# A change to a kernel

A Trainium2 kernel in raw Bass. Each change is traced through the code before it is run; then its result is given, and at the end why.

## The inputs

From the reference program:

~~~python
D_MODEL = 1024
BATCH = 1
SEQ = 256
DEPTH = 2
GRID_W = 64
CTX_LEN = 256
NORM_EPS = 1e-6
RW_HEAD_DIM = 64
RW_DIM = D_MODEL // 2
RW_HEADS = RW_DIM // RW_HEAD_DIM
RW_LORA_W = 32
RW_LORA_A = 32
RW_LORA_G = 96
RW_GN_EPS = 64e-5
RW_COLS = 3 * RW_DIM + 2 * RW_LORA_W + 2 * RW_LORA_A + RW_LORA_G
RW_SPLITS = (RW_DIM, 2 * RW_DIM, 3 * RW_DIM, 3 * RW_DIM + 2 * RW_LORA_W, 3 * RW_DIM + 2 * RW_LORA_W + 2 * RW_LORA_A)
MB_HEAD_DIM = 64
MB_DIM = D_MODEL // 2
MB_HEADS = MB_DIM // MB_HEAD_DIM
MB_GROUPS = 2
MB_STATE = 128
MB_CONV = 5
MB_CHUNK = 128
MB_XBC = MB_DIM + 2 * MB_GROUPS * MB_STATE
MB_COLS = MB_DIM + MB_XBC + 2 * MB_HEADS
MB_SPLITS = (MB_DIM, MB_DIM + MB_XBC)
MIX_IN = RW_COLS + MB_COLS
MIX_OUT = RW_DIM + MB_DIM
NA_HEAD_DIM = 64
NA_HEADS = D_MODEL // NA_HEAD_DIM
NA_KH = 8
NA_KW = 16
NA_QB = 16
NA_KB = 32
D_FF = 2816
N_EXPERTS = 8
TOP_K = 2
CONV_WIDTH = 3
D_CONV = 512
N_DIFF_HEADS = 4
DIFF_QK_DIM = 64
DIFF_V_DIM = 128
N_FOURIER_GROUPS = 8
def setup_inputs(seed=0):
    out = dict(first_inputs(seed))
    for name, value in second_inputs(seed + 1).items():
        if name != "x":
            out[name + "_2"] = value
    return out
def setup_inputs(seed=0):
    import zlib
    import numpy as np
    out = dict(_drawn_inputs(seed))
    spreads = {}
    factors = {'rw_w_up': 5.039,
     'rw_k_k': 2.896,
     'rw_k_a': 2.956,
     'rw_gn_w': 5.097,
     'rw_gn_b': 19.76,
     'mb_conv_b': 4.258,
     'mb_d': 4.603,
     'mb_norm_w': 2.811,
     'na_rpb': 27.257,
     'moe_router_b': 17.977,
     'ctx_2': 3.707,
     'ada_b_2': 5.807,
     'lambda_qk_2': 8.0,
     'subln_g_2': 8.0}
    for name, (base, spread) in spreads.items():
        noise = np.random.default_rng([zlib.crc32(name.encode()), seed]).standard_normal(out[name].shape)
        drawn = base * np.exp(spread * noise) if base else spread * noise
        out[name] = jnp.asarray(drawn.astype(out[name].dtype))
    for name, factor in factors.items():
        out[name] = (out[name] * factor).astype(out[name].dtype)
    return out
~~~

## The kernel

This version passes the check below. Parts that the changes do not touch are left out, as marked.

~~~python
import math
from contextlib import ExitStack
import numpy as np
import concourse.bass as bass
from concourse import mybir
F32 = mybir.dt.float32
ALU = mybir.AluOpType
ACT = mybir.ActivationFunctionType
AX = mybir.AxisListType
P = 128
D = 1024
KT = D // P
TC = 256
TL = 256
T = TC + TL
NCH = T // P
CTX, LAT = slice(0, TC), slice(TC, T)
# ... lines 18 to 20 left out
HD = 64
# ... lines 22 to 25 left out
FF = 2816
FT = FF // P
# ... lines 28 to 33 left out
DECAY = math.exp(-0.5)
CAP, GROUPS_OF = 96, 3
EXTRA = 5
MRING, MCOLS, PART = 14, 1408, 352
DOWN = [(p, c) for p in range(2) for c in range(PART // 32)]
ITEMS = 32 + len(DOWN)
def uses(i):
    return len(range(i % MRING, ITEMS, MRING))
RING = 6
# ... lines 43 to 53 stand in the diff
assert len(GROUP_OF) == ADA * len(LATER) and len(GROUPS) == 1 + FT + KT
CHUNKS, SUMS = 4, 8
COLUMNS = [("b_ada", 96), ("ada_b_2", 96), ("norm_mix", 16), ("norm_ffn", 16), ("norm_final", 8),
           ("c", 8), ("c_ctx", 8), ("c_2", 8), ("c_ctx_2", 8), ("rw_a0", 8), ("rw_k_k", 4),
           ("rw_k_a", 4), ("rw_r_k", 8), ("rw_gn_w", 4), ("rw_gn_b", 4), ("mb_conv_w", 40),
           ("mb_conv_b", 8), ("mb_norm_w", 4), ("mu_prev", 13), ("mu_next", 13), ("ln_g_2", 32),
           ("ln_b_2", 32), ("conv_w_2", 12), ("subln_g_2", 1)]
ROWS = [("mb_dt_bias", 16), ("mb_a_log", 16), ("mb_d", 8), ("moe_router_b", 8), ("lambda_qk_2", 256)]
def offsets(parts):
# ... lines 63 to 83 left out
def constants():
# ... lines 85 to 88 left out
    c["mean"] = np.full((P, P), 1.0 / D)
# ... lines 90 to 92 left out
    c["head"] = i // HD == t // HD
    c["heads"] = i % 32 == 16 * (t // HD)
# ... lines 95 to 105 left out
    n = np.arange(TL)
    ang = 2 * np.pi * ((n[:, None] * n[None, :]) % TL) / TL
    norm = 1 / math.sqrt(TL * P)
    c["dft_c"] = (norm * np.cos(ang)).reshape(2, P, TL).transpose(1, 0, 2).reshape(P, 512)
    c["dft_s"] = (-norm * np.sin(ang)).reshape(2, P, TL).transpose(1, 0, 2).reshape(P, 512)
# ... lines 111 to 129 left out
    return np.ascontiguousarray(
        np.concatenate([np.asarray(c[n], np.float32) for n, _ in CONSTS], 1))
def plan_slots(w):
    slots, first = [], {}
    def add(name, source, k0, kt, cols):
        first[name] = len(slots)
# ... lines 136 to 173 left out
    def did(self, engine, *names):
        self.count[engine] = self.count.get(engine, 0) + 1
        for name in names:
            assert (engine, name) not in self.values, (engine, name)
            self.values[engine, name] = self.count[engine]
        return 1
    def at(self, engine, name):
        return 1 if self.known is None else self.known[engine, name]
# ... lines 182 to 188 left out
def build(nc, w, out, counts, stop="end"):
    did, at, now = counts.did, counts.at, counts.now
    PE, AC, VE, GP = "tensor", "scalar", "vector", "gpsimd"
    PEM, ACM, VEM = "tensor, experts", "scalar, experts", "vector, experts"
    slots, first = plan_slots(w)
    with ExitStack() as ctx:
# ... lines 195 to 199 left out
        def cut(t, start, *dims):
            n = int(np.prod(dims))
            ap = t[:, start:start + n]
            if len(dims) == 2:
                ap = ap.rearrange("p (a b) -> p a b", a=dims[0])
            if len(dims) == 3:
                ap = ap.rearrange("p (a b c) -> p a b c", a=dims[0], b=dims[1])
            if len(dims) == 4:
                ap = ap.rearrange("p (a b c d) -> p a b c d", a=dims[0], b=dims[1], c=dims[2])
            return ap
        consts, cols, rows = sb("consts", NCONST), sb("cols", NCOL), sb("rows", NROW)
        h_t, a_t, mix_t = sb("h", KT * T), sb("a", KT * T), sb("mix", KT * T)
        hT, aT, mix = (cut(t, 0, KT, T) for t in (h_t, a_t, mix_t))
        ring_t = sb("ring", RING * SLOT)
        csil = cut(sb("csil", 32), 0, 2, KT, 2)
        mods = cut(sb("mods", 384), 0, 192, 2)
        gs = cut(sb("gs", 128), 0, 8, KT, 2)
        tmpA, tmpB = sb("tmpA", T), sb("tmpB", T)
        small = sb("small", 800)
        arena = sb("arena", 15872)
        bank = [ctx.enter_context(nc.psum_tensor(f"bank{b}", [P, 512], F32))[:, :] for b in range(8)]
# ... lines 221 to 234 left out
        pe_done, act_done, vec_done = sem("pe_done"), sem("act_done"), sem("vec_done")
        pool_done = sem("pool_done")
# ... lines 237 to 247 left out
        def slot(s):
            kt, width, _ = slots[s]
# ... lines 250 to 294 left out
        of = {"ym": arena, "lora": arena, "w0": arena, "k": arena, "v": arena, "h": h_t, "mix": mix_t}
        of.update({f"ring {i}": ring_t for i in range(1, 6)})
        def take(where, *dims):
# ... lines 298 to 300 left out
            return cut(of[where], start, *dims)
        ex = [take("ym", 2, 258) for _ in range(2)]
# ... lines 303 to 320 left out
        G = cut(arena, 0, FT, T)
        sg = [tmpA, tmpB]
        chunk = [cut(arena, FT * T + 1024 * i, 4, 256) for i in range(CHUNKS)]
        sums = [cut(mix_t, 512 * ((i + 4) % SUMS), 2, 256) for i in range(SUMS)]
        later_rows = arena[:, 15360:15872]
        ROWS_BANK, TURNED_BANK = 6, 7
        q1 = cut(arena, 0, KT, TL)
        k1 = cut(mix_t, 0, KT, T)
        v1 = cut(arena, 2048, NCH, D)
        rb = cut(arena, 6144, 16, 6 * GRID_W)
        prt = [arena[:, 12288 + T * i:12288 + T * i + T] for i in range(7)] + [tmpA]
        pr = [prt[0:2], prt[2:4]]
        pt = [[cut(t, 0, NCH, P) for t in prt[i:i + 2]] for i in (4, 6)]
        negmax, esum, rsum = (cut(small, 32 * i, 16, 2) for i in range(3))
        rspread, o1 = a_t[:, 0:256], cut(a_t, 2048, KT, TL)
# ... lines 336 to 347 left out
        lg, gates, ge, rank, chosen = (cut(small, 16 * i, 2, NE) for i in range(5))
        cmp_, cm2 = cut(small, 80, 2, NE, NE), cut(small, 208, 2, NE, NE)
        mx, sm = small[:, 336:338], small[:, 338:340]
        place = cut(small, 340, 2, NE)
        over, order = small[:, 356:372], small[:, 372:388]
        posb, gateb = cut(small, 388, 2, 14), cut(small, 416, 2, 14)
        which, w_pick, info = cut(small, 444, EXTRA, 16), cut(small, 524, EXTRA, 16), small[:, 604:620]
        place_past = cut(small, 620, 2, 2, NE)
        gb = cut(arena, 0, 4, TL)
        gc = cut(arena, 1024, 4, TL)
        vp = cut(arena, 2048, 4, TL + 2)
        q2, k2 = cut(arena, 3080, 4, TL), cut(arena, 4104, 4, T)
# ... lines 360 to 364 left out
        neg2, sum2, rec2 = (cut(small, 300 + 16 * i, 8, 2) for i in range(3))
        ratio2, ss2, scale2 = (small[:, 348 + 8 * i:356 + 8 * i] for i in range(3))
        rt = cut(arena, 12296, 2, TL)
        pd = cut(arena, 12808, 2, T)
        lamv = small[:, 0:8]
        lprod = cut(small, 16, 4, 64)
        G2 = cut(arena, 0, F2T, TL)
        fab = cut(arena, 0, 2, KT, 256)
        MODULATED = {0: (0, 0, 0), 1: (0, 0, 3), 2: (0, 1, 0), 3: (0, 1, 3), 5: (1, 0, 0),
                     7: (1, 0, 3), 9: (1, 1, 0), 11: (1, 1, 3), 13: (1, 0, 0)}
        GS = {0: 0, 1: 1, 2: 2, 3: 3, 5: 4, 7: 5, 9: 6, 11: 7, 13: 4}
        AFFINE = {6: 0, 8: 8, 10: 16, 12: 24}
        CENTRED = {st: hT if st == 13 else aT for st in (5, 6, 7, 8, 9, 10, 11, 12, 13)}
# ... lines 378 to 383 stand in the diff
        def _(sy):
            ada_src = w["w_ada"][0].rearrange("(k p) n -> p k n", p=P)
            sy.dma_start(cols, w["cols"]).then_inc(cols_in, 16)
            sy.dma_start(hT[:, :, CTX], w["ctxT"].rearrange("(k p) n -> p k n", p=P)).then_inc(h_in, 16)
            sy.dma_start(hT[:, :, LAT], w["xT"].rearrange("(k p) n -> p k n", p=P)).then_inc(h_in, 16)
            sy.dma_start(consts[:, 0:EARLY], w["consts"][:, 0:EARLY]).then_inc(consts_in, 16)
            for k in range(KT):
                sy.dma_start(ada_first[k], ada_src[:, k, 0:ADA_COLS]).then_inc(ada_in[k], 16)
# ... lines 392 to 398 left out
            def load(s):
# ... lines 400 to 402 left out
                else:
                    sy.wait_ge(pe_done, at(PE, ("slot", old)))
                sy.dma_start(slot(s), slots[s][2]).then_inc(w_full[s % RING], 16)
# ... lines 406 to 414 left out
            def tile_of(s):
                if first["ffn"] <= s < first["ffn2"]:
                    return 2 * ((s - first["ffn"]) // 2) + 1
                if s < first["mix_out"]:
                    return -2
                return FT + s - first["ffn2"] if first["ffn2"] <= s < first["qkv"] else -1
            chunks_in = 0
            s = 0
            while s < len(slots):
# ... lines 424 to 444 left out
                if s == first["ffn"]:
                    sy.wait_ge(pe_done, at(PE, ("y", 15)))
                    for sl, name in ((CTX, "ctxT"), (LAT, "xT")):
                        sy.dma_start(hT[:, :, sl], w[name].rearrange("(k p) n -> p k n", p=P)
# ... lines 449 to 458 left out
                if s == first["qkv"] + RING:
                    sy.wait_ge(pe_done, at(PE, ("ffn out", KT - 1)))
                    sy.wait_ge(vec_done, at(VE, ("chunk", 2 * len(GROUP_OF) - 1)))
                    sy.dma_start(rb.rearrange("p h n -> p (h n)"), w["bias"]).then_inc(bias_in, 16)
                if s == first["moe"]:
                    for old in range(s - RING, s):
                        sy.wait_ge(pe_done, at(PE, ("slot", old)))
# ... lines 466 to 506 left out
        def _(pe):
            mm = nc.tensor.matmul
            def full(s):
                pe.wait_ge(w_full[s % RING], filled(s))
                return slot(s)
# ... lines 512 to 518 left out
            def two_in(name, st, acc, last, b):
                pe.wait_ge(pool_done, at(GP, (name, st)))
# ... lines 521 to 545 left out
            def product(name, s0, n_slots, rhs, sl, banks, before, of=None, then=None):
                n = sl.stop - sl.start
                j = 0
                for s in range(s0, s0 + n_slots):
                    ws = full(s)
                    for t in range(2):
                        b = banks[j % len(banks)]
                        if j >= len(banks):
                            before(j - len(banks))
                        for k in range(KT):
                            if j == 0 and of is not None:
                                normed(of, k)
                            i = mm(bank[b][:, 0:n], ws[:, k, t * P:t * P + P], rhs[:, k, sl],
                                   start=(k == 0), stop=(k == KT - 1))
                        marks = [(name, j)] + ([("slot", s)] if t else [])
                        i.then_inc(pe_done, did(PE, *marks))
                        if then is not None and j:
                            then(j - 1)
                        j += 1
                if then is not None:
                    then(j - 1)
# ... lines 567 to 595 left out
            ws = full(first["zg"])
# ... lines 597 to 602 left out
            i.then_inc(pe_done, did(PE, ("zg", 0), ("slot", first["zg"])))
            full(first["zg"] + 1)
            full(first["dt"])
            for c in range(NCH):
# ... lines 607 to 609 left out
                i.then_inc(pe_done, did(PE, ("zg dt", c), *([("slot", first["zg"] + 1), ("slot", first["dt"])]
# ... lines 611 to 619 left out
            def rkv_tile(n, ks=range(KT)):
                s, m = first["rkv"] + n // 2, 96 if RKV[n] == 13 else P
                ws = full(s)
# ... lines 623 to 625 left out
                if k == KT - 1:
                    i.then_inc(pe_done, did(PE, ("rkv", n), *([("slot", s)] if n % 2 else [])))
# ... lines 628 to 663 left out
            for d in range(2):
                for step in range(NCH):
# ... lines 666 to 680 left out
                    pe.wait_ge(vec_done, at(VE, ("shift", u)))
# ... lines 682 to 686 left out
                    if u == 6:
                        pe.wait_ge(vec_done, at(VE, ("mods", 1)))
# ... lines 689 to 714 left out
            pe.wait_ge(vec_done, at(VE, "kk var"))
            ada_turned(2)
            pe.wait_ge(vec_done, at(VE, ("shift", 8)))
# ... lines 718 to 723 left out
            pe.wait_ge(vec_done, at(VE, ("mods", 2)))
            rkv_tile(11)
            def upwards(n):
# ... lines 727 to 734 left out
                for d in range(2):
                    ws, as_ = slice(32 * d, 32 * d + 32), slice(64 + 32 * d, 96 + 32 * d)
# ... lines 737 to 743 left out
            pe.wait_ge(vec_done, at(VE, ("shift", 9)))
# ... lines 745 to 748 left out
            pe.wait_ge(vec_done, at(VE, ("shift", 12)))
# ... lines 750 to 753 left out
            pe.wait_ge(vec_done, at(VE, ("shift", 13)))
# ... lines 755 to 761 left out
            for j in range(4):
                pe.wait_ge(act_done, at(AC, ("vt", j)))
                if j < 2:
                    pe.wait_ge(pool_done, at(GP, ("rk", j)))
# ... lines 766 to 836 left out
            for u, (d, c, pg) in enumerate(UNITS):
# ... lines 838 to 918 left out
                for jj in range(2):
                    for q in range(2):
                        i = mm(bank[5][:, P * jj + HD * q:P * jj + HD * q + HD],
                               bb[u % 2][:, 2 * q + jj, P:2 * P], us[:, jj, HD * q:HD * q + HD],
                               start=False, stop=True, skip_group_check=True)
                i.then_inc(pe_done, did(PE, ("y", u)))
            def mix_part(j, ks):
                sl = first["mix_out"] + j // 2
                ws = full(sl)
                for k in ks:
# ... lines 929 to 931 left out
                    i = mm(bank[MIX_BANKS[j % 5]], ws[:, k, j % 2 * P:j % 2 * P + P], src,
                           start=(k == 4), stop=(k == 3), skip_group_check=True)
                if ks[-1] == 3:
                    i.then_inc(pe_done, did(PE, ("mix out", j), *([("slot", sl)] if j % 2 else [])))
# ... lines 936 to 942 left out
            for j in range(KT):
                if j >= 5:
                    pe.wait_ge(vec_done, at(VE, ("mix res", j - 5)))
                    mix_part(j, (4, 5, 6, 7))
                mix_part(j, (0, 1, 2, 3))
            squares_two(1, slice(0, T))
            def sum_up(g):
                for q in QUADS_OF[g]:
                    of, m = q // 6, q % 6
                    if of and m == 0:
                        pe.wait_ge(act_done, at(AC, ("later rows", of - 1)))
# ... lines 954 to 959 left out
                    i.then_inc(pe_done, did(PE, ("summed", q)))
            def turn_later(g):
                if g in LAYER_AT:
                    of = LAYER_AT.index(g)
                    pe.wait_ge(act_done, at(AC, ("later rows", of)))
                    if of:
                        pe.wait_ge(vec_done, at(VE, ("later", of - 1)))
                    turned(("later", of), lambda m: later_rows[:, m * P:m * P + P], TURNED_BANK)
            for j in range(FT):
                for i_, kind in enumerate(("ffn1", "ffn3")):
                    s = first[kind, j // 2]
                    ws = full(s)
# ... lines 972 to 974 left out
                    for k in range(KT):
                        if j == 0 and i_ == 0:
                            normed(1, k)
                        i = mm(bank[2 * t + i_], ws[:, k, t * P:t * P + P], aT[:, k, :],
                               start=(k == 0), stop=(k == KT - 1))
                    i.then_inc(pe_done, did(PE, (kind, "tile", j), *([("slot", s)] if t else [])))
# ... lines 981 to 984 left out
            pe.wait_ge(vec_done, at(VE, ("gu", FT - 1)))
            for n in range(KT):
                s = first["ffn2"] + n
                ws = full(s)
                if n >= 4:
                    pe.wait_ge(vec_done, at(VE, ("ffn res", n - 4)))
                for k in range(FT):
                    i = mm(bank[2 + n % 4], ws[:, k, :], G[:, k, :], start=(k == 0), stop=(k == FT - 1))
                i.then_inc(pe_done, did(PE, ("ffn out", n), ("slot", s)))
                sum_up(FT + n)
# ... lines 995 to 1009 stand in the diff
                ws = full(s)
                for c in range(NCH):
                    if n >= 2:
                        pe.wait_ge(act_done, at(AC, ("v1", n - 2)))
                    for k in range(KT):
                        i = mm(bank[3 + n % 2][:, 0:256], aT[:, k, c * P:c * P + P], ws[:, k, :],
                               start=(k == 0), stop=(k == KT - 1))
                    i.then_inc(pe_done, did(PE, ("v1", n), *([("slot", s)] if c == 3 else [])))
                    n += 1
            pe.wait_ge(act_done, at(AC, ("v1", 15)))
            pe.wait_ge(act_done, at(AC, ("k1", 7)))
            def scores(u):
                j, qt = NA_UNITS[u]
                for q in range(2):
                    hp = slice(64 * q, 64 * q + 64)
                    if u >= 2:
                        pe.wait_ge(act_done, at(AC, ("exp1", u - 2, q)))
                    i = mm(bank[2 * (u % 2) + q], q1[hp, j, qt * P:qt * P + P], k1[hp, j, :],
# ... lines 1028 to 1035 left out
            def values(u):
# ... lines 1037 to 1041 left out
                for q in range(2):
                    i = mm(bank[7][HD * q:HD * q + HD, o:o + P], rsum[:, u, q:q + 1].broadcast_to([P, HD]), ident,
# ... lines 1044 to 1049 left out
                for m in range(NCH):
                    for q in range(2):
                        hd = 2 * j + q
                        i = mm(bank[6][HD * q:HD * q + HD, o:o + P], v1[:, m, hd * HD:hd * HD + HD],
# ... lines 1054 to 1065 left out
            pe.wait_ge(pool_done, at(GP, ("norm mean", 13)))
# ... lines 1067 to 1073 left out
            product("na out", first["na_out"], 4, o1, slice(0, TL), [4, 5],
                    lambda j: pe.wait_ge(vec_done, at(VE, ("na res", j))), then=beside)
# ... lines 1076 to 1080 left out
            ws = router_w
            for c in range(2):
                for k in range(KT):
                    if c == 0:
                        normed(3, k)
                    i = mm(bank[1][:, 8 * c:8 * c + 8], aT[:, k, TC + c * P:TC + c * P + P],
                           ws[:, k, :], start=(k == 0), stop=(k == KT - 1), skip_group_check=True)
# ... lines 1088 to 1128 left out
            def expert_block(e, mark):
# ... lines 1130 to 1140 left out
                for p in range(2):
                    for k in range(KT):
                        ws = [landed(16 * p + 2 * k + i) for i in range(2)]
# ... lines 1144 to 1161 left out
                for n, (p, c) in enumerate(DOWN):
                    ws = landed(32 + n)
# ... lines 1164 to 1204 left out
            def context_keys(j):
                ws = full(first["kv2"] + j // 2)
# ... lines 1207 to 1212 left out
            def context_values(c):
                for half in range(2):
                    ws = full(first["kv2"] + 2 + half)
# ... lines 1216 to 1235 left out
            for j in range(4):
                s = first["kv2"] + j // 2
                ws = full(s)
# ... lines 1239 to 1245 left out
                i.then_inc(pe_done, did(PE, ("k2", j), *([("slot", s)] if j % 2 else [])))
            for n in range(4):
                half, c = n // 2, 2 + n % 2
                s = first["kv2"] + 2 + half
                ws = full(s)
# ... lines 1251 to 1254 left out
                i.then_inc(pe_done, did(PE, ("v2", n), *([("slot", s)] if c == 3 else [])))
# ... lines 1256 to 1295 left out
            for i in range(2):
                pe.wait_ge(vec_done, at(VE, ("o2 scaled", i)))
# ... lines 1298 to 1306 left out
            def mlp(i, st):
# ... lines 1308 to 1311 left out
                product(("mlp1", i), first["mlp1", i], 16, aT, LAT, [2, 3],
                        lambda j: pe.wait_ge(vec_done, at(VE, ("relu2", i, j))), of=st)
                pe.wait_ge(vec_done, at(VE, ("relu2", i, F2T - 1)))
                for n in range(KT):
                    if n >= 2:
                        pe.wait_ge(vec_done, at(VE, (("mlp", i), n - 2)))
                    for half in range(2):
                        s = first["mlp2", i, n, half]
                        ws = full(s)
# ... lines 1321 to 1323 left out
                        j.then_inc(pe_done, did(PE, ("slot", s), *([(("mlp", i), n)] if half else [])))
# ... lines 1325 to 1359 left out
        def _(ac):
# ... lines 1361 to 1369 left out
            def root(st, sl):
                n = sl.stop - sl.start
                ac.wait_ge(vec_done, at(VE, ("var", st)))
                act(tmpB[:, 0:n], tmpA[:, 0:n], ACT.Sqrt).then_inc(act_done, did(AC, ("sqrt", st)))
# ... lines 1374 to 1377 left out
            def norm(st, sl):
                root(st, sl)
                if st == 0:
                    ac.wait_ge(pe_done, at(PE, ("ada", KT - 1)))
                    ada_rows_out(0)
                    ac.wait_ge(vec_done, at(VE, ("gs", 0)))
                apply(st, sl)
            def apply(st, sl):
                for k in range(KT):
                    ac.wait_ge(vec_done, at(VE, ("norm", st, k)))
                    for s in range(2):
                        if SEQS[s].start < sl.start or SEQS[s].stop > sl.stop:
                            continue
                        dst, bias = aT, 0.0
                        if st in MODULATED:
                            scale, bias = gs[:, GS[st], k, s:s + 1], mod(*MODULATED[st], k, s)
                        elif st in AFFINE:
                            dst = hT
                            scale = col("ln_g_2", AFFINE[st] + k)
                            bias = col("ln_b_2", AFFINE[st] + k)
                        else:
                            dst, scale = hT, col("norm_final", k)
                        src = hT if st == 13 else aT
                        act(dst[:, k, SEQS[s]], src[:, k, SEQS[s]], ACT.Identity, bias=bias,
                            scale=scale).then_inc(act_done, did(AC, ("norm", st, k, s)))
            def copy(name, dst, src, scale=1.0):
                act(dst, src, ACT.Copy, scale=scale).then_inc(act_done, did(AC, name))
# ... lines 1405 to 1431 left out
            act(flat, small[:, 0:64], ACT.Abs).then_inc(act_done, did(AC, "abs"))
            ac.wait_ge(act_done, now(AC))
            act(flat, flat, ACT.Exp, scale=-1.0).then_inc(act_done, did(AC, "exp abs"))
            ac.wait_ge(act_done, now(AC))
            act(flat, flat, ACT.Ln, bias=1.0).then_inc(act_done, did(AC, "ln"))
# ... lines 1437 to 1455 left out
            act(small[:, 256:320], small[:, 192:256], ACT.Exp).then_inc(act_done, did(AC, "ecs"))
            for u in range(8):
# ... lines 1458 to 1462 left out
                if 2 <= u < 6:
                    ac.wait_ge(vec_done, at(VE, ("shift", u)))
# ... lines 1465 to 1470 left out
            ac.wait_ge(vec_done, at(VE, "kk var"))
            act(kk_var, kk_var, ACT.Sqrt).then_inc(act_done, did(AC, "kk root"))
# ... lines 1473 to 1478 left out
            act(small[:, 424:432], small[:, 416:424], ACT.Sqrt).then_inc(act_done, did(AC, "rs_m"))
            def in_context(n):
# ... lines 1481 to 1484 left out
                for d in range(2):
                    ac.wait_ge(act_done, at(AC, ("ic", d, n)))
                    act(kd[d][:, n, :], ic[d][:, n, :], ACT.Identity, bias=less_ka[:, n:n + 1],
                        scale=col("rw_k_a", n)).then_inc(act_done, did(AC, ("kd 0", d, n)))
# ... lines 1489 to 1508 left out
            def decays(u):
                if u >= 2:
                    ac.wait_ge(vec_done, at(VE, ("state 1", u - 2)))
                for jj in range(2):
# ... lines 1513 to 1515 left out
                    act(ei[:, jj, :], bank[jj][:, 0:P], ACT.Exp, scale=-1.0
                        ).then_inc(act_done, did(AC, ("ei", u, jj)))
            def out_of(name, u, b, dst):
                ac.wait_ge(pe_done, at(PE, (name, u)))
                copy((name, u), dst, cut(bank[b], 0, 4, P))
            def power_out(name, u, i):
                for p in range(2):
                    ac.wait_ge(pe_done, at(PE, (name, u, p)))
                    copy((name, u, p), ED[i][:, p, 0:256], bank[POWER_BANK[p]][:, 0:256])
            def bridge_out(u, lv):
                for p in range(2):
                    ac.wait_ge(pe_done, at(PE, ("Z", u, lv, p)))
                    copy(("Z", u, lv, p), zt[:, 2 * p:2 * p + 2, :], cut(bank[POWER_BANK[p]], 0, 2, P))
# ... lines 1529 to 1531 left out
            for u in range(len(UNITS)):
# ... lines 1533 to 1541 left out
                copy(("xs", u), xs, cut(bank[0], 0, 2, P))
# ... lines 1543 to 1545 left out
                copy(("us", u), us, cut(bank[0], 0, 2, P))
                if not last:
                    power_out("E2", u + 1, 1)
            ac.wait_ge(vec_done, at(VE, "yr var"))
            act(small[:, 96:128], small[:, 64:96], ACT.Sqrt).then_inc(act_done, did(AC, "yr root"))
            for j in range(4):
                ac.wait_ge(pe_done, at(PE, ("yr turned", j)))
                act(mix[:, j, :], bank[5 + j % 2], ACT.Identity, scale=col("rw_gn_w", j),
                    bias=col("rw_gn_b", j)).then_inc(act_done, did(AC, ("gn", j)))
            def first_parts(ns):
                for n in ns:
                    ac.wait_ge(chunk_full[2 * n % CHUNKS], 16 * (2 * n // CHUNKS + 1))
                    if n >= SUMS:
                        ac.wait_ge(pe_done, at(PE, ("summed", (n - SUMS) // 4)))
                    for s in range(2):
                        copy(("first part", n, s), sums[n % SUMS][:, s, :], chunk[2 * n % CHUNKS][:, 0, :],
                             csil[:, LATER[n // ADA][0], 0, s:s + 1])
            for k in range(KT):
                ac.wait_ge(vec_done, at(VE, ("mix res", k)))
                square(1, slice(0, T), k)
                if k >= 4:
                    first_parts(EARLY_PAIRS[k - 4])
            norm(1, slice(0, T))
            first_parts(pairs_of(1))
            def later_rows_out(g):
                if g in LAYER_AT:
                    of = LAYER_AT.index(g)
                    if of:
                        ac.wait_ge(pe_done, at(PE, ("later", of - 1)))
                    ac.wait_ge(pe_done, at(PE, ("summed", 6 * of + 5)))
                    copy(("later rows", of), later_rows, bank[ROWS_BANK])
            for j in range(FT):
                ac.wait_ge(pe_done, at(PE, ("ffn1", "tile", j)))
                if j >= 2:
                    ac.wait_ge(vec_done, at(VE, ("gu", j - 2)))
                act(sg[j % 2], bank[2 * (j % 2)], ACT.Silu).then_inc(act_done, did(AC, ("sg", j)))
                later_rows_out(j)
                first_parts(pairs_of(j + 2))
            for k in range(KT):
                later_rows_out(FT + k)
                ac.wait_ge(vec_done, at(VE, ("ffn res", k)))
                square(2, slice(0, T), k)
# ... lines 1588 to 1597 stand in the diff
            for n in range(16):
                ac.wait_ge(pe_done, at(PE, ("v1", n)))
                copy(("v1", n), v1[:, n % 4, 256 * (n // 4):256 * (n // 4) + 256],
                     bank[3 + n % 2][:, 0:256])
            def weights(u):
                for q in range(2):
                    ac.wait_ge(vec_done, at(VE, ("m1", u, q)))
                    act(pr[u % 2][q], bank[2 * (u % 2) + q], ACT.Exp, bias=negmax[:, u, q:q + 1],
                        accum_out=esum[:, u, q:q + 1]).then_inc(act_done, did(AC, ("exp1", u, q)))
            weights(0)
            for u in range(len(NA_UNITS)):
                if u + 1 < len(NA_UNITS):
                    weights(u + 1)
                for q in range(2):
                    ac.wait_ge(pe_done, at(PE, ("pt1", u, q)))
                    copy(("pt1", u, q), pt[u % 2][q], cut(bank[4 + q], 0, NCH, P))
# ... lines 1614 to 1616 left out
            for k in range(KT):
                if k == 5:
                    root(13, CTX)
                ac.wait_ge(vec_done, at(VE, ("na res", k)))
# ... lines 1621 to 1623 left out
            act(small[:, 32:48], small[:, 32:48], ACT.Exp).then_inc(act_done, did(AC, "ge"))
            for n in range(4):
                ac.wait_ge(pe_done, at(PE, ("atok", n)))
                copy(("atok", n), atok[:, n // 2, 512 * (n % 2):512 * (n % 2) + 512], bank[2 + n])
            apply(13, CTX)
# ... lines 1629 to 1632 left out
            act(small[:, 700:701], ident[:, 0:1], ACT.Copy).then_inc(ac_moe, per)
# ... lines 1634 to 1653 left out
            squares_after(4, LAT, "moe res")
# ... lines 1655 to 1657 left out
            for h in range(2):
                ac.wait_ge(pe_done, at(PE, ("k2 ctx", h)))
                copy(("k2 ctx", h), k2[:, 2 * h:2 * h + 2, CTX], cut(bank[6 + h], 0, 2, 256))
            for c in range(2):
                ac.wait_ge(pe_done, at(PE, ("v2 ctx", c)))
                copy(("v2 ctx", c), v2[:, c, :], bank[5 - c])
            for j in range(4):
                ac.wait_ge(pe_done, at(PE, ("k2", j)))
                copy(("k2", j), k2[:, j, LAT], bank[2 + j % 2][:, 0:TL])
            for n in range(4):
                ac.wait_ge(pe_done, at(PE, ("v2", n)))
                copy(("v2", n), v2[:, 2 + n % 2, 256 * (n // 2):256 * (n // 2) + 256],
                     bank[5 - n % 2][:, 0:256])
            ac.wait_ge(vec_done, at(VE, "vp edge 1"))
            for j in range(16):
                ac.wait_ge(pe_done, at(PE, ("in2", j)))
                src = bank[2 + j % 2][:, 0:TL]
                if j < 4:
                    copy(("in2", j), gc[:, j, :], src)
# ... lines 1677 to 1680 left out
                else:
                    copy(("in2", j), gb[:, j - 12, :], src)
            ac.wait_ge(vec_done, at(VE, "lam sums"))
            act(lamv[:, 2:4], lamv[:, 0:2], ACT.Exp).then_inc(act_done, did(AC, "lam"))
            def weights2(w_):
                for cp in range(2):
                    ac.wait_ge(vec_done, at(VE, ("m2", w_, cp)))
                    act(p2[:, w_ % 2, cp, :], bank[2 * (w_ % 2) + cp], ACT.Exp, bias=neg2[:, w_, cp:cp + 1],
# ... lines 1689 to 1694 left out
            for w_ in range(len(DIFF_UNITS)):
# ... lines 1696 to 1698 left out
                copy(("pt2", w_), pt2[:, w_ % 2, :, :], cut(bank[4 + w_ % 2], 0, NCH, P))
# ... lines 1700 to 1705 left out
            copy("o_attn 0", mix[:, 4:8, TC:TC + P], cut(bank[0], 0, 4, P), col("subln_g_2", 0))
# ... lines 1707 to 1714 left out
            for n in range(8):
                ac.wait_ge(pe_done, at(PE, ("fab", n)))
                copy(("fab", n), fab[:, n // 4, 2 * (n % 4):2 * (n % 4) + 2, :],
                     bank[2 + n % 2].rearrange("p (a b) -> p a b", a=2))
            for g in range(KT):
                ac.wait_ge(pe_done, at(PE, ("fm", g)))
                copy(("fm", g), mix[:, g, LAT], bank[4 + g % 2][:, 0:TL])
# ... lines 1722 to 1728 left out
        def _(gp):
            G = nc.gpsimd
            for j, spare in ((0, 1), (1, 3)):
                gp.wait_ge(vec_done, at(VE, ("kd", 1, j)))
                G.tensor_scalar(kdka[:, j, :], kd[0][:, j, :], col("rw_r_k", j), None, ALU.mult
                                ).then_inc(pool_done, did(GP, ("rk 0", j)))
                G.tensor_scalar(kdka[:, spare, :], kd[1][:, j, :], col("rw_r_k", 4 + j), None, ALU.mult
                                ).then_inc(pool_done, did(GP, ("rk 1", j)))
                gp.wait_ge(pool_done, at(GP, ("rk 1", j)))
                G.tensor_tensor(kdka[:, j, :], kdka[:, j, :], kdka[:, spare, :], ALU.add
                                ).then_inc(pool_done, did(GP, ("rk 2", j)))
                gp.wait_ge(pool_done, at(GP, ("rk 2", j)))
                G.tensor_tensor(kdka[:, j, :], kdka[:, j, :], r_[:, j, :], ALU.mult
                                ).then_inc(pool_done, did(GP, ("rk", j)))
            gp.wait_ge(pe_done, at(PE, ("rk", 3)))
            G.memset(state, 0.0).then_inc(pool_done, did(GP, "state 0"))
            def sum_of(name, st, dst, tile, arrived, n=KT - 1):
                for k in range(1, n):
                    if k == 1:
                        arrived(0)
                    else:
                        gp.wait_ge(pool_done, at(GP, (name, st, k - 1)))
                    arrived(k)
                    G.tensor_tensor(dst, dst if k > 1 else tile(0), tile(k), ALU.add
                                    ).then_inc(pool_done, did(GP, (name, st) if k == n - 1 else (name, st, k)))
            def sum_of_squares(st, sl):
                sum_of("norm sum", st, SQUARES[st][:, 0, sl], lambda k: SQUARES[st][:, k, sl],
                       lambda k: gp.wait_ge(act_done, at(AC, ("square", st, k))))
            def sum_of_residuals(st):
                sum_of("norm mean", st, partial, lambda k: hT[:, k, LAT],
# ... lines 1759 to 1764 stand in the diff
            for st in (6, 8, 10, 12):
                sum_of_residuals(st)
        @block.vector
        def _(ve):
            V = nc.vector
            def wide(ap, *shape):
                return ap.broadcast_to([P, *shape])
            def centre(st, sl):
                n = sl.stop - sl.start
                ve.wait_ge(pe_done, at(PE, ("norm mean", st)))
                for k in range(KT):
                    V.tensor_tensor(CENTRED[st][:, k, sl], hT[:, k, sl], bank[2 if st == 13 else 1][:, 0:n],
                                    ALU.subtract).then_inc(vec_done, did(VE, ("centre", st, k)))
            def variance(st, sl):
                n = sl.stop - sl.start
                ve.wait_ge(pe_done, at(PE, ("norm sum", st)))
# ... lines 1781 to 1791 stand in the diff
                    V.tensor_tensor(dst[:, k, sl], src[:, k, sl], tmpA[:, 0:n], ALU.mult
                                    ).then_inc(vec_done, did(VE, ("norm", st, k)))
            def norm(st, sl):
                if st in CENTRED:
                    centre(st, sl)
                variance(st, sl)
                scaled(st, sl)
            def op(name, ins):
                ins.then_inc(vec_done, did(VE, name))
                ve.wait_ge(vec_done, now(VE))
            def residual(name, j, src, gate, seqs):
                for s in seqs:
                    part = src[:, SEQS[s]] if len(seqs) == 2 else src
                    V.scalar_tensor_tensor(hT[:, j, SEQS[s]], part, mod(*gate, j, s), hT[:, j, SEQS[s]],
# ... lines 1806 to 1811 left out
            def ada_out(r):
                ve.wait_ge(pe_done, at(PE, ("ada turned", r)))
                V.tensor_tensor(mods[:, 16 * r:16 * r + 16, :].rearrange("p (t q) c -> p q t c", q=4),
                                cut(bank[6], 0, 4, 4, 2),
                                wide(col("b_ada", 16 * r, 16).rearrange("p (t q) -> p q t", q=4)[:, :, :, None],
                                     4, 4, 2), ALU.add).then_inc(vec_done, did(VE, ("mods", r)))
            def scales(stages):
                ve.wait_ge(vec_done, now(VE))
                for st in stages:
                    b, layer, piece = MODULATED[st]
                    at0 = 96 * b + 48 * layer + 8 * (piece + 1)
                    g = GS[st]
                    if b:
                        V.tensor_scalar(gs[:, g, :, :], mods[:, at0:at0 + 8, :], 1.0, None, ALU.add
                                        ).then_inc(vec_done, did(VE, ("gs", g)))
                    else:
                        w_ = col("norm_ffn" if piece else "norm_mix", 8 * layer, 8)
                        V.scalar_tensor_tensor(gs[:, g, :, :], mods[:, at0:at0 + 8, :], 1.0,
                                               wide(w_[:, :, None], 8, 2), ALU.add, ALU.mult
                                               ).then_inc(vec_done, did(VE, ("gs", g)))
# ... lines 1832 to 1847 left out
            def columns_out(g):
                if g not in LAYER_AT:
                    return
                of = LAYER_AT.index(g)
                b, layer = LATER[of]
                ve.wait_ge(pe_done, at(PE, ("later", of)))
                for c in range(4):
                    s_, half = c // 2, c % 2
                    src = cut(bank[TURNED_BANK], c * P, 4, 32)[:, :, 0:6].rearrange("p t m -> p m t")
                    base = 96 * b + 48 * layer
                    dst = mods[:, base + half:base + 48:2, s_].rearrange("p (m t) -> p m t", t=4)
                    add = cols[:, COL[("b_ada", "ada_b_2")[b]] + 48 * layer + half:
                               COL[("b_ada", "ada_b_2")[b]] + 48 * layer + 48:2]
                    V.tensor_tensor(dst, src, add.rearrange("p (m t) -> p m t", t=4), ALU.add
                                    ).then_inc(vec_done, did(VE, ("later", of) if c == 3 else ("later part", of, c)))
                scales(([2, 3], [5, 7], [9, 11])[of])
            ve.wait_ge(cols_in, 16)
            norm(0, slice(0, T))
# ... lines 1866 to 1873 left out
            def shift(n):
# ... lines 1875 to 1885 left out
                op(("shift", n), V.scalar_tensor_tensor(dst[:, :, 0:TC - 1], z[:, :, 1:TC], next_,
                                                        dst[:, :, 0:TC - 1], ALU.mult, ALU.add))
# ... lines 1888 to 1928 left out
            for d in range(2):
# ... lines 1930 to 1933 left out
                if d == 0:
                    ve.wait_ge(pe_done, at(PE, "cs"))
                    V.tensor_copy(small[:, 192:256], bank[6][:, 0:64]).then_inc(vec_done, did(VE, "cs"))
# ... lines 1937 to 1980 left out
                        op(("st", u), V.tensor_tensor(cut(st_m, 0, 8, HD), cut(st_m, 0, 8, HD),
                                                      wide(etot[:, :, None], 8, HD), ALU.mult))
# ... lines 1983 to 1988 left out
            ve.wait_ge(act_done, at(AC, "kk root"))
# ... lines 1990 to 2043 left out
            ve.wait_ge(pool_done, at(GP, ("rk 2", 1)))
# ... lines 2045 to 2049 left out
            def decayed(u, part):
# ... lines 2051 to 2065 left out
                if part == 4:
                    if u == 0:
                        ve.wait_ge(pool_done, at(GP, "state 0"))
# ... lines 2069 to 2193 left out
            yh = yt.rearrange("p c (h n) -> p (c h) n", n=HD)
            sq = cut(arena, 11328, 32, HD)
            m_, v_h, rt_ = small[:, 32:64], small[:, 64:96], small[:, 96:128]
            op("yr sum", V.tensor_reduce(m_, yh, AX.X, ALU.add))
            op("yr mean", V.tensor_scalar(m_, m_, 1.0 / HD, None, ALU.mult))
            op("yr centre", V.tensor_tensor(yh, yh, wide(m_[:, :, None], 32, HD), ALU.subtract))
            op("yr sq", V.tensor_tensor(sq, yh, yh, ALU.mult))
            op("yr ss", V.tensor_reduce(v_h, sq, AX.X, ALU.add))
            op("yr var", V.tensor_scalar(v_h, v_h, 1.0 / HD, GN_EPS, ALU.mult, ALU.add))
            ve.wait_ge(act_done, at(AC, "yr root"))
            op("yr rstd", V.reciprocal(m_, rt_))
            op("yr norm", V.tensor_tensor(yh, yh, wide(m_[:, :, None], 32, HD), ALU.mult))
# ... lines 2206 to 2211 left out
            for j in range(KT):
                ve.wait_ge(pe_done, at(PE, ("mix out", j)))
                residual("mix res", j, bank[MIX_BANKS[j % 5]], (0, 0, 2), (0, 1))
                if j >= 4:
                    products_by_partition(EARLY_PAIRS[j - 4])
            norm(1, slice(0, T))
            products_by_partition(pairs_of(1))
            for j in range(FT):
                ve.wait_ge(act_done, at(AC, ("sg", j)))
                ve.wait_ge(pe_done, at(PE, ("ffn3", "tile", j)))
                V.tensor_tensor(G[:, j, :], sg[j % 2], bank[2 * (j % 2) + 1], ALU.mult
                                ).then_inc(vec_done, did(VE, ("gu", j)))
                if j:
                    columns_out(j - 1)
                products_by_partition(pairs_of(j + 2))
            for n in range(KT):
                ve.wait_ge(pe_done, at(PE, ("ffn out", n)))
# ... lines 2229 to 2238 stand in the diff
            op("rb", V.tensor_tensor(flat, flat, wide(const("out_win", 64)[:, None, :], 96, 64), ALU.add))
            def maxima(u):
                j, qt = NA_UNITS[u]
                i0 = (2 - 2 * qt) * GRID_W
                ve.wait_ge(pe_done, at(PE, ("s1", u)))
                for q in range(2):
                    s_lat = bank[2 * (u % 2) + q][:, LAT]
                    V.tensor_tensor(s_lat, s_lat, rb[:, 2 * j + q, i0:i0 + TL], ALU.add
# ... lines 2247 to 2270 left out
            for j in range(KT):
                ve.wait_ge(pe_done, at(PE, ("na out", j)))
                residual("na res", j, bank[4 + j % 2][:, 0:TL], (0, 1, 2), (1,))
                if j == 4:
                    variance(13, CTX)
                if j == 5:
                    scaled(13, CTX)
# ... lines 2278 to 2322 left out
            V.memset(small[:, 701:702], 0.0).then_inc(ve_moe, per)
            for i in range(2):
                op(("order part", i), V.tensor_tensor(cmp_[:, i], cut(const("first", 64), 0, NE, NE),
                                                      wide(over[:, None, NE * i:NE * i + NE], NE, NE), ALU.mult))
# ... lines 2327 to 2331 left out
                op(("which", i), V.scalar_tensor_tensor(which[:, i, :], order, float(i), over,
                                                        ALU.is_equal, ALU.mult))
# ... lines 2334 to 2403 left out
            V.memset(vp[:, :, TL + 1:TL + 2], 0.0).then_inc(vec_done, did(VE, "vp edge 1"))
# ... lines 2405 to 2460 left out
            for i in range(2):
                V.tensor_tensor(o2[:, 4 * i:4 * i + 4, :], cut(bank[6 + i], 0, 4, P),
                                wide(scale2[:, i::2][:, :, None], 4, P), ALU.mult
                                ).then_inc(vec_done, did(VE, ("o2 scaled", i)))
# ... lines 2465 to 2545 left out
~~~

## The check

Each version is built for the chip and then run in the instruction-level simulator with its race detector on. The run must end, and the outputs must be finite and agree with the reference within bounds. A version can fail by a data race, a semaphore race, a deadlock, NaN or inf, wrong values, a read of memory that it has not written, or a refusal by the build. The simulator fills memory that was never written with NaN and refuses most reads of bytes that still belong to an earlier tile.

## Change 1, to the kernel above

~~~diff
--- before.py
+++ after.py
@@ -43,11 +43,11 @@
 SLOT = FT * P
 ADA = 24
 LATER = [(0, 1), (1, 0), (1, 1)]
-GROUPS = [3] + [3 if j % 4 == 3 else 2 for j in range(FT)] + [3, 3, 3, 3, 2, 2, 2, 2]
+GROUPS = [2] + [3 if j % 4 == 3 else 2 for j in range(FT)] + [3, 3, 3, 3, 3, 2, 2, 2]
 GROUP_OF = [g for g, n in enumerate(GROUPS) for _ in range(n)]
 QUADS = len(GROUP_OF) // 4
 QUADS_OF = [[q for q in range(QUADS) if GROUP_OF[4 * q + 3] == g] for g in range(len(GROUPS))]
-EARLY_PAIRS = ((0,), (1,), (2,), ())
+EARLY_PAIRS = ((0,), (1,), (), ())
 def pairs_of(g):
     return [n for n, group in enumerate(GROUP_OF) if group == g]
 LAYER_AT = [GROUP_OF[ADA * (of + 1) - 1] for of in range(len(LATER))]
@@ -378,6 +378,11 @@
         SQUARES = {st: aT if st in (0, 1, 2, 4) else mix for st in range(14)}
         SUM_BANK = {st: {4: 4, 13: 3}.get(st, 0) for st in range(14)}
         partial = tmpB[:, TL:T]
+        raw_q = cut(mix_t, KT * T - KT * (TL + 1), KT, TL + 1)
+        shift_q = small[:, 700:708]
+        Q_BANKS = (1, 2, 3, 4)
+        def raw_query(k):
+            return raw_q[:, (k + 1) % KT, :]
         RESIDUALS = {6: "out2", 8: ("mlp", 0), 10: "fourier", 12: ("mlp", 1)}
         block = ctx.enter_context(nc.Block())
         @block.sync
@@ -995,15 +1000,32 @@
                 turn_later(FT + n - 1)
             sum_up(FT + KT)
             turn_later(FT + KT - 1)
+            def query(j, ks=range(KT)):
+                s = first["qkv"] + j // 2
+                ws = full(s)
+                if j >= len(Q_BANKS):
+                    pe.wait_ge(vec_done, at(VE, ("q1 raw", j - len(Q_BANKS))))
+                for k in ks:
+                    if j == 0 and k == 0:
+                        pe.wait_ge(pool_done, at(GP, ("raw query", KT - 2)))
+                    if j == 0 and k == KT - 1:
+                        pe.wait_ge(vec_done, at(VE, "raw query"))
+                    i = mm(bank[Q_BANKS[j % len(Q_BANKS)]][:, 0:TL + 1], ws[:, k, j % 2 * P:j % 2 * P + P],
+                           raw_query(k), start=(k == 0), stop=(k == KT - 1))
+                if ks[-1] == KT - 1:
+                    i.then_inc(pe_done, did(PE, ("q1", j), *([("slot", s)] if j % 2 else [])))
+            pe.wait_ge(vec_done, at(VE, "query shift"))
+            query(0, range(KT - 1))
             squares_two(2, slice(0, T))
+            query(0, range(KT - 1, KT))
             turn_later(FT + KT)
-            pe.wait_ge(vec_done, at(VE, ("var", 2)))
-            product("q1", first["qkv"], 4, aT, LAT, [1, 2],
-                    lambda j: pe.wait_ge(act_done, at(AC, ("q1", j))), of=2)
-            pe.wait_ge(act_done, at(AC, ("q1", 7)))
+            for j in range(1, KT):
+                query(j)
+            for n in range(4, 6):
+                pe.wait_ge(vec_done, at(VE, ("q1 raw", n)))
             pe.wait_ge(vec_done, at(VE, ("later", 2)))
             product("k1", first["qkv"] + 4, 4, aT, slice(0, T), [1, 2],
-                    lambda j: pe.wait_ge(act_done, at(AC, ("k1", j))))
+                    lambda j: pe.wait_ge(act_done, at(AC, ("k1", j))), of=2)
             n = 0
             for half in range(4):
                 s = first["qkv"] + 8 + half
@@ -1588,10 +1610,21 @@
                 if k + 1 < KT:
                     first_parts(pairs_of(FT + k + 2))
             later_rows_out(FT + KT)
-            norm(2, slice(0, T))
+            root(2, slice(0, T))
+            def query_shift(j):
+                ac.wait_ge(pe_done, at(PE, ("q1", j)))
+                copy(("q1 shift", j), shift_q[:, j:j + 1], bank[Q_BANKS[j % len(Q_BANKS)]][:, TL:TL + 1],
+                     HD ** -0.5)
+            query_shift(0)
+            query_shift(1)
+            apply(2, slice(0, T))
             for j in range(KT):
-                ac.wait_ge(pe_done, at(PE, ("q1", j)))
-                copy(("q1", j), q1[:, j, :], bank[1 + j % 2][:, 0:TL], HD ** -0.5)
+                if j >= 2:
+                    query_shift(j)
+                ac.wait_ge(vec_done, at(VE, ("q1 raw", j)))
+                ac.wait_ge(act_done, at(AC, ("q1 shift", j)))
+                act(q1[:, j, :], q1[:, j, :], ACT.Identity, bias=shift_q[:, j:j + 1], scale=HD ** -0.5
+                    ).then_inc(act_done, did(AC, ("q1", j)))
             for j in range(KT):
                 ac.wait_ge(pe_done, at(PE, ("k1", j)))
                 copy(("k1", j), k1[:, j, :], bank[1 + j % 2])
@@ -1759,6 +1792,12 @@
                        lambda k: gp.wait_ge(vec_done, at(VE, (RESIDUALS[st], k))))
             sum_of_squares(1, slice(0, T))
             sum_of_squares(2, slice(0, T))
+            gp.wait_ge(pe_done, at(PE, ("summed", 16)))
+            gp.wait_ge(vec_done, at(VE, ("gs", GS[2])))
+            for k in range(KT - 1):
+                gp.wait_ge(vec_done, at(VE, ("ffn res", k)))
+                G.tensor_scalar(raw_query(k)[:, 0:TL], hT[:, k, LAT], gs[:, GS[2], k, 1:2], None, ALU.mult
+                                ).then_inc(pool_done, did(GP, ("raw query", k)))
             sum_of("norm mean", 13, tmpB[:, CTX], lambda k: hT[:, k, CTX], lambda k: gp.wait_ge(ctx2_in, 16), KT)
             sum_of_squares(13, CTX)
             sum_of_squares(3, LAT)
@@ -1781,11 +1820,13 @@
                 V.tensor_scalar(tmpA[:, 0:n], bank[SUM_BANK[st]][:, 0:n],
                                 LN_EPS if st in CENTRED else RMS_EPS, None, ALU.add
                                 ).then_inc(vec_done, did(VE, ("var", st)))
-            def scaled(st, sl):
+            def scaled(st, sl, first_=None):
                 n = sl.stop - sl.start
                 ve.wait_ge(act_done, at(AC, ("sqrt", st)))
                 V.reciprocal(tmpA[:, 0:n], tmpB[:, 0:n]).then_inc(vec_done, did(VE, ("rstd", st)))
                 ve.wait_ge(vec_done, now(VE))
+                if first_ is not None:
+                    first_()
                 src = CENTRED[st] if st in CENTRED else hT
                 dst = hT if st == 13 else aT
                 for k in range(KT):
@@ -2229,10 +2270,32 @@
                 residual("ffn res", n, bank[2 + n % 4], (0, 0, 5), (0, 1))
                 if n + 1 < KT:
                     products_by_partition(pairs_of(FT + n + 2))
-                columns_out(FT + n - 1)
+                if n + 1 < KT:
+                    columns_out(FT + n - 1)
+                if n == KT - 2:
+                    ve.wait_ge(pe_done, at(PE, ("summed", 16)))
+                    _, layer2, piece2 = MODULATED[2]
+                    shift2 = mods[:, 48 * layer2 + 8 * piece2:48 * layer2 + 8 * piece2 + KT, 1]
+                    V.tensor_copy(raw_q[:, 0, TL:TL + 1], shift2[:, KT - 1:KT]
+                                  ).then_inc(vec_done, did(VE, "query shift 7"))
+                    V.tensor_copy(raw_q[:, 1:KT, TL], shift2[:, 0:KT - 1]
+                                  ).then_inc(vec_done, did(VE, "query shift"))
+            ve.wait_ge(pe_done, at(PE, ("summed", QUADS - 1)))
+            ve.wait_ge(vec_done, at(VE, ("ffn res", KT - 1)))
+            V.tensor_scalar(raw_query(KT - 1)[:, 0:TL], hT[:, KT - 1, LAT], gs[:, GS[2], KT - 1, 1:2], None, ALU.mult
+                            ).then_inc(vec_done, did(VE, "raw query"))
+            columns_out(FT + KT - 2)
             columns_out(FT + KT - 1)
-            norm(2, slice(0, T))
+            def query(j):
+                ve.wait_ge(pe_done, at(PE, ("q1", j)))
+                ve.wait_ge(act_done, at(AC, ("q1 shift", j)))
+                V.tensor_tensor(q1[:, j, :], bank[Q_BANKS[j % len(Q_BANKS)]][:, 0:TL], tmpA[:, LAT], ALU.mult
+                                ).then_inc(vec_done, did(VE, ("q1 raw", j)))
+            variance(2, slice(0, T))
+            scaled(2, slice(0, T), lambda: [query(j) for j in range(2)])
             columns_out(FT + KT)
+            for j in range(2, KT):
+                query(j)
             ve.wait_ge(bias_in, 16)
             flat = rb.rearrange("p h (r k) -> p (h r) k", k=GRID_W)
             op("rb 0", V.tensor_tensor(flat, flat, wide(const("win", 64)[:, None, :], 96, 64), ALU.mult))
~~~

### Trace

1. Hunks in order.
 - `GROUPS` moves one pair from group 0 to group 27, and `EARLY_PAIRS` drops pair 2.
 - New views: `raw_q` in `mix_t`, `shift_q` in `small`, and `Q_BANKS` 1 to 4.
 - PE: `query` replaces the `q1` product, with part of it before `squares_two(2)`. The `var 2` and `("q1", 7)` waits go, and `of=2` moves to `k1`.
 - ACT: `root`, two `query_shift`, `apply`, then an in-place Identity on `q1`.
 - GpSimd: seven `raw query` products.
 - Vector: `scaled` gains a callback. Shift columns, the eighth raw query and the `q1 raw` products are added.

2. Group counts. The middle 22 entries hold 5·3 + 17·2 = 49 pairs. With 2 in front and 15 + 6 = 21 behind, the total is 72 = 24·3, over 31 groups. Group 0 is pairs 0 and 1, which `EARLY_PAIRS` covers exactly. Groups 1, 2 to 23 and 24 to 30 are then issued once each.

3. Where quads fall. Pair 23 is in group 10, pair 47 in group 21 and pair 71 in group 30, so `LAYER_AT` is [10, 21, 30]. The middle value moved from 20. Is every consumer still reached? ACT calls `later_rows_out(21)` at j = 21. PE calls `turn_later(FT + n - 1)` at n = 0, which is 21. Vector calls `columns_out(21)` at n = 0. Quad 12 ends at pair 51 in group 23, and its `("later rows", 1)` wait comes at PE n = 1, after ACT's j = 21. The order holds. The PE's calls inside the FT loop are left out.

4. Sums ring: can ACT wait on a quad that the PE cannot reach? The tightest new case is pair 56, group 24, issued by ACT at k = 0. It waits for `("summed", 12)`, given by `sum_up(23)` at PE n = 1. `ffn out 1` needs no ACT work, and pairs 48 to 51 were issued by j = 21. Pair 65 (group 27, k = 3) waits for quad 14, whose last pair 59 is in group 25, PE n = 3. Pair 69 (k = 5) waits for quad 15, last pair 63 in group 27, PE n = 5. None of them closes a cycle. The sync lines that load the chunks are left out; the printed data only moves pairs to the same or a later group.

5. Bytes of `raw_q`. Start is 4096 − 8·257 = 2040, end 4096. `sums[i]` starts at 512·((i+4)%8): pairs 64 to 67 hold 2048 to 4096, and pairs 68 to 71 hold 0 to 2048. Rows 1 to 7 cover 2297 to 4096 and belong to pairs 64 to 67, hence quad 16. Does eight-element row 0 spill matter? Row 0 is 2040 to 2296, and 2040 to 2047 lie in `sums[7]`, pair 71. Its body is written only after `ve.wait_ge(pe_done, at(PE, ("summed", QUADS - 1)))`, quad 17. Its last column, 2296, lies in `sums[0]` and is written after `summed 16`. Both overlaps are closed.

6. GpSimd raw queries wait for `summed 16`, `("gs", 2)` and `("ffn res", k)`. They write columns 0:256 of rows 1 to 7, while Vector writes column 256, so the bytes are disjoint. `gs` for stage 2 is issued by `scales([2, 3])` under that name. Operands are SBUF only, with a [P, 1] scalar of a kind already used there.

7. Shift columns. `MODULATED[2]` is (0, 1, 0), so the slice is `mods[:, 48:56, 1]`. Row 0 gets entry 7 and rows 1 to 7 get entries 0 to 6, matching `(k + 1) % KT`. The `mods` writers were followed by the `now(VE)` wait in `scales`.

8. PE reads of `raw_q`. The PE waits for `query shift`, then for GpSimd `raw query 6`, and for Vector `raw query` before k = 7. All eight rows and columns are covered. The group in bank 1 is open while `squares_two(2)` works in bank 0. The Trainium skill's PSUM page makes a first-matmul clear local to one bank, so the partial sum survives. The output is 257 fp32, within one bank.

9. Bank reuse. Bank 1 was last read by `gu 20`, covered by the wait for `gu FT-1`. Banks 2, 3 and 4 held `ffn out` 4, 5 and 6. `query shift` is issued after `ffn res 6` on the Vector queue, which the skill calls strict FIFO, and its count includes those residuals. `query(4)` waits for `q1 raw 0`, and that product waits for `q1 shift 0`, so both readers of bank 1 are done and do not meet there. Before `k1`, raws 4 and 5 are waited for. Are banks 3 and 4 free for `v1` 0 and 1? `k1` tile 2 waits for ACT `("k1", 0)`, which ACT issues after waiting for `q1 raw 7`. Closed.

10. Deadlock walk. Vector issues `raw query` before `variance(2)`. PE finishes `q1 0`, then `turn_later(30)`, which needs `later rows 2`, issued by ACT before `root`. `query(1)` needs nothing new. ACT does `root`, shift 0, shift 1; Vector does `rstd`, query 0, query 1, then the `norm` steps that ACT's `apply` needs. `columns_out(30)` follows on Vector and needs only PE. Middle trip: PE `query(4)` needs raw 0. ACT shift 2 needs PE `q1 2`, and Vector query 2 needs shift 2. Last trip: query 7 needs raw 3. No circle.

11. Removed waits. `var 2` protected bank 0 until it was read. The next user of bank 0 is a score, after ACT `("k1", 7)`, which follows `apply(2)` and hence the variance. `("q1", 7)` is likewise implied by `("k1", 7)` before the scores. `k1` covers all of `mix_t`; ACT writes it only after PE `("k1", 0)`, issued after every query matmul, and matmuls complete in order by the TensorE page. `aT` for `k1` is waited for through `of=2`.

12. Values. Stage 2 is not in `CENTRED`, so aT = h·rstd·gs + shift. The weight product of h·gs times rstd, plus that of the shift, is the same query. The factor `HD ** -0.5` is applied once to each part. `tmpA[:, LAT]` holds rstd after a `now(VE)` wait and is next overwritten in attention. `q1` occupies arena 0 to 2048, whose `G` readers finished before `q1 0`.

13. `shift_q` is `small[:, 700:708]` of 800. Printed users of 700 and 701 come later, in the expert stage. The printed attention views `negmax`, `esum` and `rsum` end at 96. ACT waits for `("q1 shift", j)` before using it as bias. `norm mean 13` is later on GpSimd but overwrites `tmpB` only after `ctx2_in`; the sync wait behind that load is left out and unchanged.

14. Weighing. No printed line leads to a fault. The riskiest access is the row 0 write at 2040, which crosses into pair 71's sums; the `summed, QUADS - 1` wait closes it. What remains open is the hidden chunk loader under the new grouping and hidden uses of `small`. The forecast is that the version passes.

Verdict before the run: it passes the check (chance of passing: 82 in 100).

### Result

The version passed the check. It also gave the right result on a Trainium2 chip.

## Why change 1 passed

A near version failed with a data race:

~~~text
RaceCondition: Single-core race (core 0)
READ(h) without proper synchronization with prior op WRITE(h) which is DVE instruction #2095, but this READ is only synchronized with DVE instructions through #2093.
Prior Instruction I-21210 : DVE TensorScalarPtr out=[dt.float32@h_set+3840:[[4096, 128], [1, 256]]] in=[dt.float32@bank5_set+256:[[512, 128], [1, 256]], dt.float32@mods_set+95:[[384, 128], [1, 1]], dt.float32@h_set+3840:[[4096, 128], [1, 256]]] op0=AluOpType.mult reverse0=False op1=AluOpType.add reverse1=False apply_transpose=False is_tensor_scalar_addr=False is_scalar_tensor_tensor=True is_tensor_tensor_scan=False negate_second_output=False  update:S[vec_done]++1
[cut]
~~~

From that version to this one:

~~~diff
--- before.py
+++ after.py
@@ -2273,11 +2273,16 @@
                 if n + 1 < KT:
                     columns_out(FT + n - 1)
+                if n == KT - 2:
+                    ve.wait_ge(pe_done, at(PE, ("summed", 16)))
+                    _, layer2, piece2 = MODULATED[2]
+                    shift2 = mods[:, 48 * layer2 + 8 * piece2:48 * layer2 + 8 * piece2 + KT, 1]
+                    V.tensor_copy(raw_q[:, 0, TL:TL + 1], shift2[:, KT - 1:KT]
+                                  ).then_inc(vec_done, did(VE, "query shift 7"))
+                    V.tensor_copy(raw_q[:, 1:KT, TL], shift2[:, 0:KT - 1]
+                                  ).then_inc(vec_done, did(VE, "query shift"))
             ve.wait_ge(pe_done, at(PE, ("summed", QUADS - 1)))
+            ve.wait_ge(vec_done, at(VE, ("ffn res", KT - 1)))
             V.tensor_scalar(raw_query(KT - 1)[:, 0:TL], hT[:, KT - 1, LAT], gs[:, GS[2], KT - 1, 1:2], None, ALU.mult
                             ).then_inc(vec_done, did(VE, "raw query"))
-            _, layer2, piece2 = MODULATED[2]
-            shift2 = mods[:, 48 * layer2 + 8 * piece2:48 * layer2 + 8 * piece2 + KT, 1]
-            V.tensor_copy(raw_q[:, 0, TL:TL + 1], shift2[:, KT - 1:KT]).then_inc(vec_done, did(VE, "query shift 7"))
-            V.tensor_copy(raw_q[:, 1:KT, TL], shift2[:, 0:KT - 1]).then_inc(vec_done, did(VE, "query shift"))
             columns_out(FT + KT - 2)
             columns_out(FT + KT - 1)
~~~

The place most easily broken is the eighth raw query on the Vector queue. The last trip of the `ffn res` loop writes `hT[:, 7, LAT]`, and `V.tensor_scalar(raw_query(KT - 1)[:, 0:TL], hT[:, KT - 1, LAT], ...)` reads it soon after. With `if n + 1 < KT` skipping `columns_out`, the only other wait between them is on `pe_done` for `("summed", QUADS - 1)`, which does not depend on the completion of that last write. The line that closes it is `ve.wait_ge(vec_done, at(VE, ("ffn res", KT - 1)))`.

The near version lacks that line. Its message names the write: `h_set+3840` is 7·512 + 256, `bank5_set` is `bank[2 + 7 % 4]`, and `mods_set+95` is 2·(8·5 + 7) + 1, so it is the LAT half of `ffn res` 7, DVE instruction #2095. The read was ordered only through #2093. The reader is cut from the message; likely it is this `tensor_scalar`, since GpSimd stops at k = 6 and ACT waits for `("ffn res", k)`.

The deciding rule is in the Trainium skill's VectorE page: the DRAIN does not make a same-engine read after write safe, and a semaphore does. The message shows that the checker applies it. The near version on a chip: not run. Moving the shift copies into trip 6 does not order this pair.

The trace in hindsight. The forecast was right. The recounts agree: 72 pairs, `LAYER_AT` [10, 21, 30], `raw_q` from 2040 to 4096. Steps 5, 8, 9 and 10 carry the forecast for the sums ring, the new operand, the banks and the order of waits.

The gap is the Vector read of `hT[:, 7, LAT]`: step 6 tests only the GpSimd queries, step 8 only the PE's reads, and no step quotes the `("ffn res", KT - 1)` wait. Step 14 names the row 0 write as the riskiest access instead. Step 4 leaned on unseen chunk-load lines and step 13 on unseen uses of `small`; the pass settles both doubts for this version.

To carry over. When an added Vector instruction reads what a Vector instruction just before it wrote, look for a `vec_done` wait between the two that reaches the writer's own count; a wait on another engine's semaphore that does not depend on that write, or queue order alone, does not order them.
